# A change to a kernel

A Trainium2 kernel in Tile. Each change is traced through the code before it is run; then its result is given, and at the end why.

## The inputs

From the reference program:

~~~python
D_MODEL = 1024
BATCH = 1
SEQ = 1024
DEPTH = 1
CHUNK = 64
MEM_LEN = 256
CONV_DIM = D_MODEL
CONV_WIDTH = 3
SB_HEADS = 16
SB_HEAD_DIM = 64
SB_DIM = SB_HEADS * SB_HEAD_DIM
SB_BLOCK = 128
X_HEADS = 4
X_HEAD_DIM = 256
X_DIM = X_HEADS * X_HEAD_DIM
N_BRANCH = 3
D_FF = 4 * D_MODEL
EPS = 1e-6
IN_SPLITS = [CONV_DIM, CONV_DIM, CONV_DIM, SB_DIM, SB_DIM, SB_DIM, X_DIM, N_BRANCH * D_MODEL]
IN_COLS = int(sum(IN_SPLITS))
kernel_name = "hybrid_conv_stickbreaking_memxattn_block"
_drawn_inputs = setup_inputs
def setup_inputs(seed: int = 0) -> dict:
    key = jax.random.key(seed)
    ks = jax.random.split(key, 20)
    f32 = jnp.float32
    def nrm(k, shape, fan_in):
        return jax.random.normal(k, shape, f32) * (fan_in ** -0.5)
    def gain(k, shape):
        return 1.0 + 0.02 * jax.random.normal(k, shape, f32)
    L = DEPTH
    return {
        "x": jax.random.normal(ks[0], (BATCH, SEQ, D_MODEL), f32),
        "mem": jax.random.normal(ks[1], (BATCH, MEM_LEN, D_MODEL), f32),
        "g_mix": gain(ks[2], (L, D_MODEL)),
        "g_mem": gain(ks[3], (L, D_MODEL)),
        "w_in": nrm(ks[4], (L, D_MODEL, IN_COLS), D_MODEL),
        "conv_w": nrm(ks[5], (L, CONV_WIDTH, CONV_DIM), CONV_WIDTH),
        "w_conv_out": nrm(ks[6], (L, CONV_DIM, D_MODEL), CONV_DIM),
        "w_sb_out": nrm(ks[7], (L, SB_DIM, D_MODEL), SB_DIM),
        "q_norm_g": gain(ks[8], (L, X_HEAD_DIM)),
        "k_norm_g": gain(ks[9], (L, X_HEAD_DIM)),
        "w_mem_kv": nrm(ks[10], (L, D_MODEL, 2 * X_DIM), D_MODEL),
        "w_x_out": nrm(ks[11], (L, X_DIM, D_MODEL), X_DIM),
        "w_out": nrm(ks[12], (L, D_MODEL, D_MODEL), D_MODEL),
        "g_mlp": gain(ks[13], (L, D_MODEL)),
        "w_up": nrm(ks[14], (L, D_MODEL, D_FF), D_MODEL),
        "w_down": nrm(ks[15], (L, D_FF, D_MODEL), D_FF),
    }
def setup_inputs(seed=0):
    import zlib
    import numpy as np
    out = dict(_drawn_inputs(seed))
    spreads = {}
    factors = {'g_mix': 2.896, 'g_mem': 8.0, 'q_norm_g': 8.0, 'k_norm_g': 8.0, 'g_mlp': 12.154}
    for name, (base, spread) in spreads.items():
        noise = np.random.default_rng([zlib.crc32(name.encode()), seed]).standard_normal(out[name].shape)
        drawn = base * np.exp(spread * noise) if base else spread * noise
        out[name] = __import__('jax').numpy.asarray(drawn.astype(out[name].dtype))
    for name, factor in factors.items():
        out[name] = (out[name] * factor).astype(out[name].dtype)
    return out
~~~

## The kernel

This version passes the check below. Parts that the changes do not touch are left out, as marked.

~~~python
from contextlib import ExitStack
import numpy as np
import concourse.bass as bass
import concourse.tile as tile
from concourse import mybir
from concourse.masks import make_identity
from concourse._compat import with_exitstack
F32 = mybir.dt.float32
F32R = mybir.dt.float32r
AF = mybir.ActivationFunctionType
ALU = mybir.AluOpType
AX = mybir.AxisListType
P = 128
T = 1024
D = 1024
M = 256
KT = D // P
NPAIR = 8
NXH = 4
NM = M // P
# ... lines 21 to 23 left out
C_CONV, C_GMIX, C_GMEM, C_GMLP, C_GQ, C_GK, C_N = 0, 24, 32, 40, 48, 50, 52
CT_H, CT_B, CT_C, CT_Q, CT_K, CT_XQ, CT_G = 0, 8, 16, 24, 32, 48, 56
N_PAGES = 40
def f32v(ap):
    return ap.bitcast(F32)
@with_exitstack
def block_kernel(ctx, tc, x, mem, small, w_in, w_v, w_kv, w_co, w_so, w_xo, w_out, w_up, w_dn, out):
    nc = tc.nc
    const = ctx.enter_context(tc.tile_pool(name="const", bufs=1))
    rawp = ctx.enter_context(tc.tile_pool(name="rawp", bufs=4))
    whlp = ctx.enter_context(tc.tile_pool(name="whlp", bufs=3))
    pgp = ctx.enter_context(tc.tile_pool(name="pgp", bufs=N_PAGES))
    stp = ctx.enter_context(tc.tile_pool(name="stp", bufs=8))
    hpp = ctx.enter_context(tc.tile_pool(name="hpp", bufs=3))
    ps_d = ctx.enter_context(tc.tile_pool(name="ps_d", bufs=3, space=bass.MemoryType.PSUM))
    ps_z = ctx.enter_context(tc.tile_pool(name="ps_z", bufs=2, space=bass.MemoryType.PSUM))
    ps_t = ctx.enter_context(tc.tile_pool(name="ps_t", bufs=2, space=bass.MemoryType.PSUM))
    ps_o = ctx.enter_context(tc.tile_pool(name="ps_o", bufs=1, space=bass.MemoryType.PSUM))
    dram = ctx.enter_context(tc.tile_pool(name="dram", bufs=1, space=bass.MemoryType.DRAM))
    uid = [0]
    def nm(s):
        uid[0] += 1
        return f"{s}_{uid[0]}"
    def page(dt=F32R, shape=(P, 1024)):
        return pgp.tile(list(shape), dt, tag="pg", name=nm("pg"))
    def stat(n):
        return stp.tile([P, n], F32, tag=f"st{n}", name=nm("st"))
    def pd():
        return ps_d.tile([P, 512], F32, tag="d", name=nm("d"))
    def pz():
        return ps_z.tile([P, 512], F32, tag="z", name=nm("z"))
    def pt():
        return ps_t.tile([P, 512], F32, tag="t", name=nm("t"))
    def po():
        return ps_o.tile([P, 512], F32, tag="o", name=nm("o"))
    def load(src):
        raw = rawp.tile([P, 1024], F32, tag="raw", name=nm("raw"))
        nc.sync.dma_start(out=raw, in_=src)
        return raw
    pin = [True]
# ... lines 64 to 69 left out
    def halves(raw, paged=False):
        if paged:
            hl = (page(), page())
        else:
            w = whlp.tile([P, 2, 1024], F32R, tag="whl", name=nm("whl"))
            hl = (w[:, 0, :], w[:, 1, :])
        split_w(raw, hl)
        return hl
    def unit(src, paged=False):
        return halves(load(src), paged)
    def split(src, hi, lo, scale=None):
        if scale is None:
            nc.scalar.copy(hi, src)
            nc.vector.tensor_tensor(out=lo, in0=src, in1=f32v(hi), op=ALU.subtract)
        else:
            nc.scalar.activation(hi, src, AF.Copy, scale=scale)
            nc.vector.scalar_tensor_tensor(
                out=lo, in0=src, scalar=scale, in1=f32v(hi), op0=ALU.mult, op1=ALU.subtract
            )
    def mm3(ps, pairs):
        n = len(pairs)
        for i, ((ah, al), (bh, bl)) in enumerate(pairs):
# ... lines 92 to 94 left out
    def cut(hl, a, b):
        return (hl[0][:, a:b], hl[1][:, a:b])
    ident = const.tile([P, P], F32, name="ident")
    make_identity(nc, ident)
    sm = const.tile([P, C_N], F32, name="sm")
# ... lines 100 to 102 left out
    ones = const.tile([P, 1], F32, name="ones")
# ... lines 104 to 106 left out
    def rstd(ss, n, dim):
        a = stat(n)
        nc.vector.tensor_scalar(
            out=a, in0=ss, scalar1=1.0 / dim, scalar2=EPS, op0=ALU.mult, op1=ALU.add
        )
        r = stat(n)
        nc.gpsimd.tensor_tensor(out=r, in0=a, in1=mhalf[:, 0:n], op=ALU.pow)
        return r
    def normed(src):
        ss = stat(1)
        xn = page(F32)
        nc.scalar.activation(xn, src, AF.Square, accum_out=ss)
# ... lines 119 to 125 stand in the diff
            t = page(F32)
            nc.sync.dma_start(out=t, in_=src[r0 + i * P : r0 + (i + 1) * P, :])
            tiles.append(t)
        return tiles
    def norm_transpose(rows, dst, gcol):
        n = len(rows) * P
        for k in range(KT):
            tp = pt()
            for i, r in enumerate(rows):
                nc.tensor.transpose(tp[:, i * P : (i + 1) * P], r[:, k * P : (k + 1) * P], ident)
            hi, lo = dst(k)
            split(tp[:, 0:n], hi, lo, scale=sm[:, gcol + k : gcol + k + 1])
            yield
    def run(gen):
        for _ in gen:
            pass
    def chain(*gens):
        for g in gens:
            yield from g
    def fill(gen, n):
        for _ in range(n):
            next(gen, None)
    def weave(a, b, n=1):
        for _ in a:
            fill(b, n)
        run(b)
    def mm3_steps(ps, pairs, cuts=2):
        n = len(pairs)
        for i, ((ah, al), (bh, bl)) in enumerate(pairs):
            nc.tensor.matmul(ps, lhsT=ah, rhs=bh, start=i == 0, stop=False)
            nc.tensor.matmul(ps, lhsT=ah, rhs=bl, start=False, stop=False)
            nc.tensor.matmul(ps, lhsT=al, rhs=bh, start=False, stop=i == n - 1)
            if (i + 1) % (n // cuts) == 0:
                yield
# ... lines 160 to 166 stand in the diff
        got = []
# ... lines 168 to 217 stand in the diff
                ps,
                [
                    (cut(mem_t[k], i * P, (i + 1) * P), cut(us[k // 4], (k % 4) * 256, (k % 4) * 256 + 256))
                    for k in range(KT)
                ],
# ... lines 223 to 232 stand in the diff
        for h in range(NXH):
            nc.scalar.activation(
                junk[:, h * 256 : h * 256 + 256],
                kn[i][:, h * 256 : h * 256 + 256],
                AF.Square,
                accum_out=ss[:, h : h + 1],
            )
        r = rstd(ss, 4, 256)
        for h in range(NXH):
# ... lines 242 to 247 stand in the diff
    xrows = load_rows(x, 0, 4)
    mts = [normed(t) for t in mrows]
    mnt = [(page(), page()) for _ in range(2)]
    mem_t = [cut(mnt[k // 4], (k % 4) * M, (k % 4 + 1) * M) for k in range(KT)]
    kv_split(0)
    run(norm_transpose(mts, lambda k: mem_t[k], C_GMEM))
    kv_split(1)
    kv_load(2)
# ... lines 256 to 287 stand in the diff
            for d2 in range(2):
                for i in range(NM):
                    nc.tensor.transpose(
                        tp[:, d2 * M + i * P : d2 * M + (i + 1) * P],
                        kn[i][:, (2 * dp + d2) * P : (2 * dp + d2 + 1) * P],
                        ident,
                    )
            yield
            for d2 in range(2):
# ... lines 297 to 318 stand in the diff
        for tp2 in range(2):
            ps = pz()
            for t2 in range(2):
                t = 4 * th + 2 * tp2 + t2
                mm3(
                    ps[:, t2 * M : t2 * M + M],
                    [(cut(q[d2], t * P, (t + 1) * P), kx(h, d2)) for d2 in range(2)],
                )
            t0 = 4 * th + 2 * tp2
# ... lines 328 to 332 left out
            for t2 in range(2):
                nc.scalar.activation(
# ... lines 335 to 337 left out
                    scale=sc[:, t0 + t2 : t0 + t2 + 1],
# ... lines 339 to 346 left out
    def x_transpose(p):
        pT = (page(), page())
        for i in range(NM):
            tp = pt()
            for t4 in range(4):
                nc.tensor.transpose(tp[:, t4 * P : (t4 + 1) * P], p[:, t4, i * P : (i + 1) * P], ident)
            split(tp, pT[0][:, i * 512 : i * 512 + 512], pT[1][:, i * 512 : i * 512 + 512])
        return pT
    def x_values(h, th, pT):
        for d2 in range(2):
            ps = pd()
            c0 = h * 256 + d2 * P
            mm3(ps, [(cut(vx[i], c0, c0 + P), cut(pT, i * 512, i * 512 + 512)) for i in range(NM)])
            ob = hpp.tile([P, 512], F32, tag="hp", name=nm("ox"))
            nc.scalar.copy(ob, ps)
            nc.gpsimd.dma_start(out=o_scr[1][2 * h + d2][:, th * 512 : th * 512 + 512], in_=ob)
    def v_steps():
        us = [unit(w_v[0, kp], True) for kp in range(4)]
        for cg in range(2):
            un = []
            for j in range(8):
                if cg == 0 and j >= 4:
                    un.append(unit(w_v[1, j - 4], True))
                ps = pd()
                yield from mm3_steps(
# ... lines 372 to 378 stand in the diff
                    ],
                )
                vv = hpp.tile([P, 512], F32, tag="hp", name=nm("vv"))
                nc.scalar.copy(vv, ps)
                nc.gpsimd.dma_start(
# ... lines 384 to 412 stand in the diff
        w = unit(w_in[CT_K + p])
        for th in range(2):
            s = slice(th * 512, th * 512 + 512)
            def done(ps):
                nc.scalar.copy(ka[A, s], ps[A])
                nc.scalar.copy(kb[B, s], ps[B])
                nc.vector.tensor_tensor(out=la[A, s], in0=ps[A], in1=f32v(ka[A, s]), op=ALU.subtract)
                nc.vector.tensor_tensor(out=lb[B, s], in0=ps[B], in1=f32v(kb[B, s]), op=ALU.subtract)
            yield from project_steps(w, th, done)
        for t_, to, from_ in ((ka, B, A), (kb, A, B), (la, B, A), (lb, A, B)):
# ... lines 423 to 425 left out
        for th in range(2):
            s = slice(th * 512, th * 512 + 512)
            def done(ps):
                nc.scalar.copy(qa[A, s], ps[A])
                nc.scalar.copy(qb[B, s], ps[B])
                nc.vector.tensor_tensor(out=qa[B, s], in0=ps[A], in1=f32v(qa[A, s]), op=ALU.subtract)
                nc.vector.tensor_tensor(out=qb[A, s], in0=ps[B], in1=f32v(qb[B, s]), op=ALU.subtract)
            yield from project_steps(w, th, done)
        st.update(q=(qa, qb), k=(ka, kb), kl=(la, lb))
    def sb_v(p):
        raw = load(v_scr[p // 4][:, p % 4, :])
        v = []
        for jh in range(2):
            vt = page(F32R, (P, 4, 2, P))
            to = vt.rearrange("p j h e -> p (j h) e")
            src = raw[:, jh * 512 : jh * 512 + 512].rearrange("p (a e) -> p a e", a=8)
# ... lines 442 to 444 left out
    ROWS = ((A, B), (B, A))
    def sb_weights(st, hd, i):
        q, kh, kl = st["q"][hd], st["k"][hd], st["kl"][hd]
        W = (i + 1) * P
        be, eo = page(F32), page(F32)
# ... lines 450 to 458 left out
        for t_, fill_ in ((eo, 1.0), (be, 0.0)):
            nc.gpsimd.affine_select(
# ... lines 461 to 464 left out
                fill=fill_,
# ... lines 466 to 474 left out
    def sb_transpose(be, i, aT):
        tcol = slice((i % 2) * P, (i % 2) * P + P)
        for c in range(1 + (i >= 4)):
            n = min(4, i + 1 - 4 * c)
            tp = pt()
# ... lines 480 to 483 left out
            for j in range(0, n, 2):
                m_ = min(2, n - j)
                src = tp[:, j * P : (j + m_) * P].rearrange("p (j t) -> p j t", j=m_)
                dst = aT[2 * c + j // 2]
                split(src, dst[:, 0:m_, 0, tcol], dst[:, 0:m_, 1, tcol])
    def sb_values(st, hd, g, aT):
        rows, other = ROWS[hd]
# ... lines 491 to 502 left out
        tmp = hpp.tile([P, 512], F32, tag="hp", name=nm("tmp"))
# ... lines 504 to 508 left out
    def gate_steps(b, d):
        w = unit(w_in[CT_G + 8 * b + d])
        g = page(F32)
        for th in range(2):
            yield from project_steps(
                w,
                th,
# ... lines 516 to 522 stand in the diff
        w = unit(w_in[CT_H + c])
        for th in range(2):
            s = slice(th * 512, th * 512 + 512)
            yield from project_steps(w, th, lambda ps: nc.scalar.copy(ch[:, s], ps))
        w = unit(w_in[CT_C + c])
        for th in range(2):
            s = slice(th * 512, th * 512 + 512)
# ... lines 530 to 564 stand in the diff
        gens = [gate_steps(b, p) for b in range(3)]
        nfill = 12
        if p + 1 < NPAIR:
            gens.insert(2, sb_qk(p + 1, nxt))
            nfill += 8
        else:
            gens.append(conv_steps(0))
            nfill += 9
        more = chain(*gens)
        weight = [i + 4 for i in range(8)]
        total, seen, used = 2 * sum(weight), 0, 0
        for hd in range(2):
            aT = {}
            for i in range(8):
# ... lines 579 to 589 left out
                    todo.append((step[0] + 3, lambda st=st, hd=hd, g=i // 2, aT=aT: sb_values(st, hd, g, aT.pop(g))))
                seen += weight[i]
                goal = nfill * seen // total
                half = (goal - used + 1) // 2
                fill(more, half)
                todo.sort(key=lambda e: e[0])
                flush(0)
# ... lines 597 to 610 stand in the diff
    wo = []
    for b, wsrc in ((0, w_co), (1, w_so), (2, w_xo)):
        ob, ob_next = ob_next, []
        for d in range(KT):
            if b < 2:
                ob_next.append(unit(o_scr[b][d], True))
# ... lines 617 to 622 left out
            for th in range(2):
# ... lines 624 to 628 left out
                else:
                    nc.vector.tensor_tensor(out=g[:, s], in0=ps, in1=g[:, s], op=ALU.mult)
                    nc.vector.tensor_tensor(out=m[d][:, s], in0=m[d][:, s], in1=g[:, s], op=ALU.add)
                if b == 2:
                    t_ = page(F32R, (P, 2, 512))
                    mT[d, th] = (t_[:, 0, :], t_[:, 1, :])
# ... lines 635 to 711 stand in the diff
            wo.append(unit(w_out[ch, len(wo) - 4 * ch], True))
        for t in range(8):
            th, i = t // 4, t % 4
            if ch == 0:
                acc[t] = page(F32)
                nc.sync.dma_start(out=acc[t], in_=x[t * P : (t + 1) * P, :])
            ps = pd()
            steps = mm3_steps(
                ps,
                [
                    (cut(mT[k, th], i * P, (i + 1) * P), cut(wo[4 * ch + k // 2], (k % 2) * 512, (k % 2) * 512 + 512))
                    for k in range(KT)
                ],
# ... lines 725 to 731 stand in the diff
            run(steps)
            nc.vector.tensor_tensor(out=acc[t][:, s], in0=ps, in1=acc[t][:, s], op=ALU.add)
            if ch == 1:
# ... lines 735 to 804 stand in the diff
            vec(fc[:, 1, :], fc[:, 0, :], ALU.subtract, fa[:, 0, :])
            self.put("s1", fc[:, 0, :])
            self.put("s2", fc[:, 1, :])
            vec(fa[:, 1, :], fa[:, 0, :], ALU.subtract, fa[:, 1, :])
            self.put("s3", fa[:, 1, :])
            self.put("12", fb[:, 0, :])
            s4 = self.half()
            vec(s4, fb[:, 0, :], ALU.subtract, fc[:, 1, :])
# ... lines 813 to 864 stand in the diff
    blk, raws, fst, sec, tt = {}, {}, {}, {}, {}
    def block(q, kh, dh):
        got = []
        for kp in range(2):
            t_ = pair()
            nc.sync.dma_start(out=flat(t_), in_=w_dn[kh, dh, q, kp])
# ... lines 871 to 876 left out
        raws[n] = [
            load(f_scr[NAMES[j], q][:, 2 * kp : 2 * kp + 2, :].rearrange("p a b -> p (a b)")) for kp in range(2)
        ]
# ... lines 880 to 885 left out
    def prep(n, kp):
# ... lines 887 to 890 left out
        t_ = tt.get((q, kp))
        if j == 1:
            vec(flat(t_), flat(b[12]), ALU.subtract, flat(b[11]))
        elif j == 2:
            vec(flat(t_), flat(b[22]), ALU.subtract, flat(t_))
        elif j == 4:
            vec(flat(b[12]), flat(b[22]), ALU.subtract, flat(b[12]))
        elif j == 6:
# ... lines 899 to 905 stand in the diff
    prep(0, 1)
    for t in range(8):
        acc[t] = page(F32)
        nc.gpsimd.dma_start(out=acc[t], in_=x_scr[t])
    for n in range(PARTS):
        q, j = divmod(n, 7)
# ... lines 912 to 918 left out
        t0, dh = TO[j]
        s = slice(dh * 512, dh * 512 + 512)
        for i in range(4):
            chain_mm(
# ... lines 923 to 925 left out
                first=j in (0, 1, 5),
                last=j in (3, 5, 6),
# ... lines 928 to 933 left out
def _layout(i):
    def cols(w):
        return w.reshape(8, P, -1, P).transpose(2, 1, 0, 3).reshape(-1, P, 1024)
    def rows(w, cg, n=2):
# ... lines 938 to 941 left out
    w_in = a["w_in"][0]
# ... lines 943 to 962 left out
def kernel(**inputs):
# ... lines 964 to 967 left out
    for name, v in _layout(inputs).items():
        v = np.ascontiguousarray(v)
        arrays[f"in_{name}"] = v
        args.append(
            nc.dram_tensor(f"in_{name}", v.shape, mybir.dt.from_np(v.dtype), kind="ExternalInput").ap()
        )
    args.append(nc.dram_tensor("out_0", (T, D), F32, kind="ExternalOutput").ap())
# ... lines 975 to 978 left out
~~~

## The check

Each version is built for the chip and then run in the instruction-level simulator with its race detector on. The run must end, and the outputs must be finite and agree with the reference within bounds. A version can fail by a data race, a semaphore race, a deadlock, NaN or inf, wrong values, a read of memory that it has not written, or a refusal by the build. The simulator fills memory that was never written with NaN and refuses most reads of bytes that still belong to an earlier tile. Tile gives a tile its slot at its first write; tiles of one tag take their slots in the order in which the code first writes them, while other ready work may be reordered; a deadlock over slots is found when the kernel is built.

## Change 1, to the kernel above

~~~diff
--- before.py
+++ after.py
@@ -119,7 +119,6 @@
         r = rstd(ss, 1, D)
         nc.vector.tensor_scalar_mul(xn, src, r)
         return xn
-    hT = [None] * KT
     def load_rows(src, r0, n):
         tiles = []
         for i in range(n):
@@ -160,7 +159,7 @@
     def project_steps(w, th, done, cuts=2):
         ps = pd()
         yield from mm3_steps(
-            ps, [(cut(w, k * P, (k + 1) * P), cut(hT[k], th * 512, th * 512 + 512)) for k in range(KT)], cuts
+            ps, [(cut(w, k * P, (k + 1) * P), hx(k, th)) for k in range(KT)], cuts
         )
         done(ps)
     def project(w, th):
@@ -168,50 +167,206 @@
         for _ in project_steps(w, th, got.append):
             pass
         return got[0]
-    def x_dst(th):
-        def dst(k):
-            if hT[k] is None:
-                hT[k] = (page(), page())
-            return cut(hT[k], th * 512, th * 512 + 512)
-        return dst
-    xq_w = {}
-    def xq_half(h, st, d2, th, cuts=2):
-        if th == 0:
-            if (h, d2) not in xq_w:
-                xq_w[h, d2] = unit(w_in[CT_XQ + 2 * h + d2])
-            st["q"][d2] = (page(), page())
-            st["sq"][d2] = page(F32)
-        def done(ps):
-            s = slice(th * 512, th * 512 + 512)
-            nc.scalar.activation(st["sq"][d2][:, s], ps, AF.Square)
-            q = st["q"][d2]
-            split(ps, q[0][:, s], q[1][:, s], scale=sm[:, C_GQ + d2 : C_GQ + d2 + 1])
-            if d2 == 1:
-                sq = st["sq"]
-                nc.gpsimd.tensor_tensor(out=sq[0][:, s], in0=sq[0][:, s], in1=sq[1][:, s], op=ALU.add)
-        yield from project_steps(xq_w[h, d2], th, done, cuts)
-    def xq_scale(st):
-        sq = st["sq"]
-        pss = pt()
-        for t in range(8):
-            nc.tensor.matmul(
-                pss[:, t : t + 1], lhsT=sq[0][:, t * P : (t + 1) * P], rhs=ones, start=True, stop=True
-            )
-        r = rstd(pss[:, 0:8], 8, 256)
-        st["sc"], st["nsc"] = stat(8), stat(8)
-        nc.vector.tensor_scalar_mul(st["sc"], r, 1.0 / 16.0)
-        nc.vector.tensor_scalar_mul(st["nsc"], r, -1.0 / 16.0)
-    def xq_new():
-        return {"q": [None, None], "sq": [None, None]}
+    order = tc.keep_in_program_order
+    def vec(out, a, op, b):
+        order(nc.vector.tensor_tensor(out=out, in0=a, in1=b, op=op))
+    def act(out, in_, f=AF.Copy, **kw):
+        order(nc.scalar.activation(out, in_, f, **kw))
+    def flat(t):
+        return t.rearrange("p a b -> p (a b)")
+    def pair(dt=F32):
+        return page(dt, (P, 2, 512))
+    def split_o(src, hi, lo):
+        act(hi, src)
+        vec(lo, src, ALU.subtract, f32v(hi))
+    def split_pair(t):
+        hi, lo = pair(F32R), pair(F32R)
+        split_o(flat(t), flat(hi), flat(lo))
+        return [(hi[:, j, :], lo[:, j, :]) for j in range(2)]
+    def whl_pair(src):
+        w = whlp.tile([P, 2, 1024], F32R, tag="whl", name=nm("whl"))
+        split_o(src, w[:, 0, :], w[:, 1, :])
+        return [cut((w[:, 0, :], w[:, 1, :]), j * 512, j * 512 + 512) for j in range(2)]
+    def chain_mm(ps, a, b, first=False, last=False):
+        n = len(a)
+        for i, ((ah, al), (bh, bl)) in enumerate(zip(a, b)):
+            go = dict(skip_group_check=not first)
+            m_ = nc.tensor.matmul(ps, lhsT=ah, rhs=bh, start=first and i == 0, stop=False, **go)
+            if i == 0:
+                order(m_)
+            nc.tensor.matmul(ps, lhsT=ah, rhs=bl, start=False, stop=False, **go)
+            nc.tensor.matmul(ps, lhsT=al, rhs=bh, start=False, stop=i == n - 1, **go)
+    class Seconds:
+        def __init__(self, gcol, keep=None):
+            self.gcol, self.keep = gcol, keep
+            self.h = {n: [None] * 4 for n in ("11", "21", "12", "22", "t1", "t2", "t3", "t4")}
+            self.raw, self.new, self.p22 = [None] * 4, [None] * 4, None
+        def tile(self, rows, k, dst):
+            tp = pt()
+            for i, r in enumerate(rows):
+                nc.tensor.transpose(tp[:, i * P : (i + 1) * P], r[:, k * P : (k + 1) * P], ident)
+            nc.scalar.activation(dst, tp, AF.Copy, scale=sm[:, self.gcol + k : self.gcol + k + 1])
+        def first(self, rows):
+            for kk in range(4):
+                raw = self.raw[kk] = pair()
+                for j in range(2):
+                    self.tile(rows, kk + 4 * j, raw[:, j, :])
+                    yield
+                hi, lo = pair(F32R), pair(F32R)
+                split(flat(raw), flat(hi), flat(lo))
+                self.h["11"][kk], self.h["21"][kk] = ((hi[:, j, :], lo[:, j, :]) for j in range(2))
+        def second_a(self, rows, kk):
+            r0, r1, ta = self.raw[kk], pair(), pair()
+            for j in range(2):
+                self.tile(rows, kk + 4 * j, r1[:, j, :])
+            if self.keep:
+                nc.gpsimd.dma_start(out=self.keep[kk // 2][:, kk % 2, :], in_=r1[:, 0, :])
+            vec(ta[:, 0, :], r1[:, 0, :], ALU.subtract, r0[:, 0, :])
+            vec(ta[:, 1, :], r1[:, 1, :], ALU.subtract, ta[:, 0, :])
+            self.h["t1"][kk], self.h["t2"][kk] = split_pair(ta)
+            vec(r0[:, 0, :], r1[:, 1, :], ALU.subtract, r1[:, 0, :])
+            vec(r0[:, 1, :], r0[:, 1, :], ALU.subtract, ta[:, 1, :])
+            self.new[kk] = r1
+        def second_b(self, kk):
+            self.h["t3"][kk], self.h["t4"][kk] = split_pair(self.raw[kk])
+            if kk % 2 == 0:
+                self.p22 = pair(F32R), pair(F32R)
+            j = kk % 2
+            self.h["22"][kk] = tuple(t_[:, j, :] for t_ in self.p22)
+            split_o(self.new[kk][:, 1, :], *self.h["22"][kk])
+    def col4(w):
+        return [cut(w, kk * P, kk * P + P) for kk in range(4)]
+    class Unit:
+        def __init__(self, s1, s2, sec):
+            self.s1_, self.s2_, self.h = s1, s2, sec.h
+        def load(self):
+            self.r1 = load(self.s1_)
+            self.r2 = load(self.s2_)
+        def w1(self):
+            self.a11, self.a12 = whl_pair(self.r1)
+        def w2(self):
+            self.sa = pair()
+            a21, a22 = self.r2[:, 0:512], self.r2[:, 512:1024]
+            vec(self.sa[:, 1, :], a21, ALU.add, a22)
+            vec(self.sa[:, 0, :], self.sa[:, 1, :], ALU.subtract, self.r1[:, 0:512])
+            self.s2, self.s1 = whl_pair(flat(self.sa))
+        def w3(self):
+            sb = pair()
+            vec(sb[:, 0, :], self.r1[:, 0:512], ALU.subtract, self.r2[:, 0:512])
+            vec(sb[:, 1, :], self.r1[:, 512:1024], ALU.subtract, self.sa[:, 0, :])
+            self.s3, self.s4 = whl_pair(flat(sb))
+        def w4(self):
+            w = pair(F32R)
+            self.a22 = (w[:, 0, :], w[:, 1, :])
+            split_o(self.r2[:, 512:1024], *self.a22)
+        def half(self):
+            return hpp.tile([P, 512], F32, tag="hp", name=nm("xh"))
+        def p1(self):
+            self.a, self.x0 = pd(), self.half()
+            chain_mm(self.a, col4(self.a11), self.h["11"], first=True)
+            act(self.x0, self.a)
+        def p2(self):
+            c = pz()
+            chain_mm(c, col4(self.a12), self.h["21"], first=True, last=True)
+            vec(self.dst(0, 0), c, ALU.add, self.x0)
+            self.post(0, 0)
+        def p6(self):
+            chain_mm(self.a, col4(self.s2), self.h["t2"])
+            self.xu = pair()
+            act(self.xu[:, 0, :], self.a)
+        def p5(self):
+            self.c = pz()
+            chain_mm(self.c, col4(self.s1), self.h["t1"], first=True)
+            act(self.xu[:, 1, :], self.c)
+        def p7(self):
+            chain_mm(self.a, col4(self.s3), self.h["t3"])
+            vec(self.dst(1, 1), self.a, ALU.add, self.xu[:, 1, :])
+            self.post(1, 1)
+        def p3(self):
+            chain_mm(self.c, col4(self.s4), self.h["22"], last=True)
+            vec(self.dst(0, 1), self.c, ALU.add, self.xu[:, 0, :])
+            self.post(0, 1)
+        def p4(self):
+            chain_mm(self.a, col4(self.a22), self.h["t4"], last=True)
+            self.direct(self.a)
+        tiles = None
+        def dst(self, i, j):
+            if self.tiles is None:
+                self.tiles = [None, None]
+            if self.tiles[i] is None:
+                self.tiles[i] = pair()
+            return self.tiles[i][:, j, :]
+        def post(self, i, j):
+            pass
+        def direct(self, a):
+            act(self.dst(1, 0), a)
+        def fin(self):
+            pass
+    def drive(U, extra):
+        extra = iter(extra)
+        def ex():
+            next(extra, lambda: None)()
+        NU = len(U)
+        U[0].load()
+        U[1].load()
+        U[0].w1()
+        U[1].w1()
+        for u in range(2):
+            ex()
+            U[u].p1()
+            ex()
+            U[u].p2()
+            U[u].w2()
+        for u in range(2):
+            ex()
+            U[u].p6()
+            ex()
+            U[u].p5()
+        for u in range(NU):
+            un = U[u]
+            nx = U[u + 1] if u + 1 < NU else None
+            if u == 0:
+                un.w3()
+            if u < 2:
+                un.w4()
+            else:
+                un.p1()
+                U[u - 1].fin()
+                un.w3()
+                un.p2()
+                un.w4()
+            if u + 2 < NU:
+                U[u + 2].load()
+            if u >= 2:
+                un.p6()
+                un.p5()
+            if u >= 1 and nx:
+                nx.w1()
+            un.p7()
+            if u == 0:
+                nx.w3()
+            elif nx:
+                nx.w2()
+            un.p3()
+            un.p4()
+            if u == 0:
+                un.fin()
+        U[NU - 1].fin()
+    q_scr = [[dram.tile([P, 1024], F32, name=f"qscr_{h}_{d2}") for d2 in range(2)] for h in range(NXH)]
+    u_scr = [dram.tile([P, 1024], F32, name=f"uscr_{c}") for c in range(KT)]
+    kv_scr = [[dram.tile([P, 1024], F32, name=f"kvscr_{n}_{i}") for i in range(NM)] for n in range(2)]
+    h12_scr = [dram.tile([P, 2, 512], F32, name=f"h12scr_{i}") for i in range(2)]
+    sec_h = Seconds(C_GMIX, h12_scr)
+    def hx(k, th):
+        return sec_h.h[("11", "12", "21", "22")[2 * (k // 4) + th]][k % 4]
     kv_w = {}
     def kv_load(cg):
         kv_w[cg] = [load(w_kv[cg, kp]) for kp in range(2)]
     def kv_split(cg):
-        if cg not in kv_w:
-            kv_load(cg)
-        kv_w[cg] = [halves(r, True) for r in kv_w[cg]]
+        kv_w[cg] = [halves(r, kp == 1) for kp, r in enumerate(kv_w[cg])]
     def kv(cg):
         us = kv_w.pop(cg)
+        to = kn if cg < 4 else vr
         for i in range(NM):
             ps = pd()[:, 0:256]
             yield from mm3_steps(
@@ -223,10 +378,7 @@
                 4,
             )
             c0 = (cg % 4) * 256
-            if cg < 4:
-                nc.scalar.copy(kn[i][:, c0 : c0 + 256], ps)
-            else:
-                split(ps, vx[i][0][:, c0 : c0 + 256], vx[i][1][:, c0 : c0 + 256])
+            nc.scalar.copy(to[i][:, c0 : c0 + 256], ps)
     def k_norm(i):
         ss = stat(4)
         junk = page(F32)
@@ -242,6 +394,7 @@
             nc.vector.tensor_scalar_mul(
                 kn[i][:, h * 256 : h * 256 + 256], kn[i][:, h * 256 : h * 256 + 256], r[:, h : h + 1]
             )
+        nc.gpsimd.dma_start(out=kv_scr[0][i], in_=kn[i])
     mrows = load_rows(mem, 0, NM)
     kv_load(0)
     kv_load(1)
@@ -256,32 +409,104 @@
     kn = [page(F32) for _ in range(NM)]
     run(kv(0))
     rows0 = [normed(t) for t in xrows]
+    kv_load(3)
     run(kv(1))
-    xq_raw = [load(w_in[CT_XQ + d2]) for d2 in range(2)]
     xrows = load_rows(x, 512, 4)
     kv_split(2)
-    kv2 = kv(2)
-    for k, _ in enumerate(norm_transpose(rows0, x_dst(0), C_GMIX)):
-        fill(kv2, 1)
-        if k in (2, 5):
-            xq_w[0, k // 3] = halves(xq_raw[k // 3])
-    run(kv2)
-    st0 = xq_new()
-    run(xq_half(0, st0, 0, 0))
+    weave(sec_h.first(rows0), kv(2))
     kv_split(3)
+    kv_load(4)
     rows1 = [normed(t) for t in xrows]
-    run(xq_half(0, st0, 1, 0))
-    kv_split(4)
-    weave(norm_transpose(rows1, x_dst(1), C_GMIX), kv(3))
-    vx = [(page(), page()) for _ in range(NM)]
-    kv_split(5)
-    run(kv(4))
+    run(kv(3))
+    kv_load(5)
     for i in range(NM):
         k_norm(i)
-    run(xq_half(0, st0, 0, 1))
-    kv_split(6)
-    run(kv(5))
+    del kn
+    vr = [page(F32) for _ in range(NM)]
+    for kk in range(4):
+        kv_split(4 + kk)
+        steps = kv(4 + kk)
+        fill(steps, 4)
+        if kk + 6 < 8:
+            kv_load(kk + 6)
+        sec_h.second_a(rows1, kk)
+        run(steps)
+    for i in range(NM):
+        nc.gpsimd.dma_start(out=kv_scr[1][i], in_=vr[i])
+    pin[0] = False
+    class QUnit(Unit):
+        def __init__(self, h):
+            super().__init__(w_in[CT_XQ + 2 * h], w_in[CT_XQ + 2 * h + 1], sec_h)
+            self.to = q_scr[h]
+        def fin(self):
+            for i in range(2):
+                nc.gpsimd.dma_start(out=self.to[i], in_=flat(self.tiles[i]))
+    def tap(c, j):
+        return sm[:, C_CONV + 3 * c + j : C_CONV + 3 * c + j + 1]
+    def taps(c, prod, cv, act, stt):
+        act(cv, prod, AF.Copy, scale=tap(c, 2))
+        for j in (1, 2):
+            stt(
+                out=cv[:, j:1024],
+                in0=prod[:, 0 : 1024 - j],
+                scalar=tap(c, 2 - j),
+                in1=cv[:, j:1024],
+                op0=ALU.mult,
+                op1=ALU.add,
+            )
+    class HUnit(Unit):
+        def __init__(self, c):
+            super().__init__(w_in[CT_H + c], w_in[CT_H + c + 1], sec_h)
+    class CUnit(Unit):
+        def __init__(self, c, hu):
+            super().__init__(w_in[CT_C + c], w_in[CT_C + c + 1], sec_h)
+            self.c0, self.hu = c, hu
+        def fin(self):
+            self.cv = []
+            for i in range(2):
+                prod = flat(self.tiles[i])
+                vec(prod, prod, ALU.mult, flat(self.hu.tiles[i]))
+                cv = flat(self.hu.tiles[i])
+                taps(self.c0 + i, prod, cv, act, lambda **kw: order(nc.vector.scalar_tensor_tensor(**kw)))
+                self.cv.append(cv)
+            self.tiles = self.hu.tiles = None
+    class BUnit(Unit):
+        def __init__(self, c, cu):
+            super().__init__(w_in[CT_B + c], w_in[CT_B + c + 1], sec_h)
+            self.c0, self.cu = c, cu
+        def fin(self):
+            for i in range(2):
+                b = flat(self.tiles[i])
+                vec(b, b, ALU.mult, self.cu.cv[i])
+                nc.gpsimd.dma_start(out=u_scr[self.c0 + i], in_=b)
+            self.cu.cv = self.tiles = None
+    units = [QUnit(h) for h in range(NXH)]
+    for c in range(2, KT, 2):
+        hu = HUnit(c)
+        cu = CUnit(c, hu)
+        units += [hu, cu, BUnit(c, cu)]
+    drive(units, [lambda kk=kk: sec_h.second_b(kk) for kk in range(4)])
+    h12 = [load(t.rearrange("p a b -> p (a b)")) for t in h12_scr]
+    kn = [page(F32) for _ in range(NM)]
+    for i in range(NM):
+        nc.sync.dma_start(out=kn[i], in_=kv_scr[0][i])
+    for kk in range(4):
+        if kk % 2 == 0:
+            p12 = pair(F32R), pair(F32R)
+        j = kk % 2
+        sec_h.h["12"][kk] = tuple(t_[:, j, :] for t_ in p12)
+        split_o(h12[kk // 2][:, j * 512 : j * 512 + 512], *sec_h.h["12"][kk])
+    o_scr = [
+        [dram.tile([P, 1024], F32, name=f"oscr_{b}_{k}") for k in range(KT)] for b in range(2)
+    ]
+    g_scr = [
+        [dram.tile([P, 1024], F32, name=f"gscr_{b}_{k}") for k in range(KT)] for b in range(3)
+    ]
+    v_scr = [dram.tile([P, 4, 1024], F32, name=f"vscr_{c}") for c in range(2)]
     kx_t = [(page(), page()) for _ in range(2)]
+    def kx(h, d2):
+        dt_ = 2 * h + d2
+        return cut(kx_t[dt_ // 4], (dt_ % 4) * M, (dt_ % 4 + 1) * M)
     def k_transpose():
         for dp in range(4):
             tp = pt()
@@ -297,22 +522,28 @@
                 hi, lo = kx(dp, d2)
                 split(tp[:, d2 * M : d2 * M + M], hi, lo, scale=sm[:, C_GK + d2 : C_GK + d2 + 1])
             yield
-    def kx(h, d2):
-        dt_ = 2 * h + d2
-        return cut(kx_t[dt_ // 4], (dt_ % 4) * M, (dt_ % 4 + 1) * M)
-    weave(k_transpose(), xq_half(0, st0, 1, 1, 8))
-    kv_split(7)
-    run(kv(6))
-    xq_scale(st0)
-    run(kv(7))
-    pin[0] = False
-    o_scr = [
-        [dram.tile([P, 1024], F32, name=f"oscr_{b}_{k}") for k in range(KT)] for b in range(2)
-    ]
-    g_scr = [
-        [dram.tile([P, 1024], F32, name=f"gscr_{b}_{k}") for k in range(KT)] for b in range(3)
-    ]
-    v_scr = [dram.tile([P, 4, 1024], F32, name=f"vscr_{c}") for c in range(2)]
+    def xq_load(h):
+        return {"raw": [load(q_scr[h][d2]) for d2 in range(2)]}
+    def xq_split(st):
+        st["q"] = [(page(), page()) for _ in range(2)]
+        sq = [page(F32) for _ in range(2)]
+        for d2 in range(2):
+            raw = st["raw"][d2]
+            nc.scalar.activation(sq[d2], raw, AF.Square)
+            split(raw, *st["q"][d2], scale=sm[:, C_GQ + d2 : C_GQ + d2 + 1])
+        nc.gpsimd.tensor_tensor(out=sq[0], in0=sq[0], in1=sq[1], op=ALU.add)
+        st["sq"] = sq[0]
+    def xq_scale(st):
+        sq = st["sq"]
+        pss = pt()
+        for t in range(8):
+            nc.tensor.matmul(
+                pss[:, t : t + 1], lhsT=sq[:, t * P : (t + 1) * P], rhs=ones, start=True, stop=True
+            )
+        r = rstd(pss[:, 0:8], 8, 256)
+        st["sc"], st["nsc"] = stat(8), stat(8)
+        nc.vector.tensor_scalar_mul(st["sc"], r, 1.0 / 16.0)
+        nc.vector.tensor_scalar_mul(st["nsc"], r, -1.0 / 16.0)
     def x_scores(h, st, th):
         q, sc, nsc = st["q"], st["sc"], st["nsc"]
         p = page(F32, (P, 4, M))
@@ -372,7 +603,7 @@
                     ps,
                     [
                         (
-                            cut(hT[k], j * P, (j + 1) * P),
+                            cut(hx(k, j // 4), (j % 4) * P, (j % 4) * P + P),
                             cut(us[k // 2], (k % 2) * 512, (k % 2) * 512 + 512),
                         )
                         for k in range(KT)
@@ -384,29 +615,6 @@
                     out=v_scr[cg][:, :, j * P : (j + 1) * P], in_=vv.rearrange("p (a e) -> p a e", a=4)
                 )
             us = un
-    vgen = v_steps()
-    for h in range(NXH):
-        if h + 1 < NXH:
-            st1 = xq_new()
-            more = chain(*(xq_half(h + 1, st1, d2, th) for d2 in range(2) for th in range(2)))
-        else:
-            st1, more = None, vgen
-        p0 = x_scores(h, st0, 0)
-        fill(more, 2)
-        p1 = x_scores(h, st0, 1)
-        fill(more, 2)
-        t0 = x_transpose(p0)
-        fill(more, 1)
-        x_values(h, 0, t0)
-        fill(more, 1)
-        t1 = x_transpose(p1)
-        fill(more, 2)
-        if st1:
-            run(more)
-            xq_scale(st1)
-        x_values(h, 1, t1)
-        st0 = st1
-    run(vgen)
     A, B = slice(0, 64), slice(64, 128)
     def sb_qk(p, st):
         ka, kb, la, lb = page(), page(), page(), page()
@@ -516,7 +724,7 @@
                 lambda ps: nc.scalar.activation(g[:, th * 512 : th * 512 + 512], ps, AF.Sigmoid),
             )
         nc.gpsimd.dma_start(out=g_scr[b][d], in_=g)
-    u = []
+    u0 = []
     def conv_steps(c):
         prod = page(F32)
         ch = page(F32)
@@ -530,35 +738,58 @@
             yield from project_steps(
                 w, th, lambda ps: nc.vector.tensor_tensor(out=prod[:, s], in0=ps, in1=ch[:, s], op=ALU.mult)
             )
-        cv = page(F32)
-        def tap(j):
-            return sm[:, C_CONV + 3 * c + j : C_CONV + 3 * c + j + 1]
-        nc.scalar.activation(cv, prod, AF.Copy, scale=tap(2))
-        for j in (1, 2):
-            nc.vector.scalar_tensor_tensor(
-                out=cv[:, j:1024],
-                in0=prod[:, 0 : 1024 - j],
-                scalar=tap(2 - j),
-                in1=cv[:, j:1024],
-                op0=ALU.mult,
-                op1=ALU.add,
-            )
+        cv = ch
+        taps(c, prod, cv, nc.scalar.activation, nc.vector.scalar_tensor_tensor)
         w = unit(w_in[CT_B + c])
-        hl = (page(), page())
+        if c == 0:
+            u0.append((page(), page()))
         for th in range(2):
             s = slice(th * 512, th * 512 + 512)
             def done(ps):
                 nc.vector.tensor_tensor(out=cv[:, s], in0=ps, in1=cv[:, s], op=ALU.mult)
-                split(cv[:, s], hl[0][:, s], hl[1][:, s])
+                if c == 0:
+                    split(cv[:, s], u0[0][0][:, s], u0[0][1][:, s])
+                else:
+                    nc.gpsimd.dma_start(out=u_scr[c][:, s], in_=cv[:, s])
             yield from project_steps(w, th, done)
-        u.append(hl)
     nxt = {}
-    run(sb_qk(0, nxt))
+    vgen = v_steps()
+    fill(vgen, 17)
+    st0 = xq_load(0)
+    vr = [load(kv_scr[1][i]) for i in range(NM)]
+    weave(k_transpose(), vgen)
+    vx = [halves(r, True) for r in vr]
+    xq_split(st0)
+    more = chain(sb_qk(0, nxt), conv_steps(1))
+    fill(more, 1)
+    xq_scale(st0)
+    st1 = None
+    for h in range(NXH):
+        if h + 1 < NXH:
+            st1 = xq_load(h + 1)
+        p0 = x_scores(h, st0, 0)
+        fill(more, 1)
+        p1 = x_scores(h, st0, 1)
+        fill(more, 1)
+        t0 = x_transpose(p0)
+        fill(more, 1)
+        x_values(h, 0, t0)
+        if h + 1 < NXH:
+            xq_split(st1)
+        fill(more, 1)
+        t1 = x_transpose(p1)
+        fill(more, 1)
+        if h + 1 < NXH:
+            xq_scale(st1)
+        x_values(h, 1, t1)
+        st0 = st1
+    run(more)
     todo = []
     def flush(n):
         while todo and todo[0][0] <= step[0] - n:
             todo.pop(0)[1]()
     step = [0]
+    u = []
     for p in range(NPAIR):
         st, nxt = nxt, {}
         st.update(p=p)
@@ -597,14 +828,17 @@
                 fill(more, goal - used - half)
                 used = goal
                 step[0] += 1
+                if p == NPAIR - 1 and hd == 1 and i in (3, 5, 6, 7):
+                    u.append(unit(u_scr[1 + len(u)], True))
         if p + 1 < NPAIR:
             run(more)
     while todo:
         todo.pop(0)[1]()
         fill(more, 1)
+    while len(u) < KT - 1:
+        u.append(unit(u_scr[1 + len(u)], True))
     run(more)
-    for c in range(1, KT):
-        run(conv_steps(c))
+    u = u0 + u
     m = []
     mT = {}
     ob_next = u
@@ -635,77 +869,13 @@
                     split(m[d][:, s], t_[:, 0, :], t_[:, 1, :])
     acc = [None] * 8
     rows = []
+    sec_f = Seconds(C_GMLP)
     x_scr = [dram.tile([P, 1024], F32, name=f"xscr_{t}") for t in range(8)]
     f_scr = {
         (n, q): dram.tile([P, 4, 512], F32, name=f"fscr_{n}_{q}")
         for n in ("11", "12", "22", "s1", "s2", "s3", "s4")
         for q in range(NQ)
     }
-    order = tc.keep_in_program_order
-    def vec(out, a, op, b):
-        order(nc.vector.tensor_tensor(out=out, in0=a, in1=b, op=op))
-    def act(out, in_, f=AF.Copy, **kw):
-        order(nc.scalar.activation(out, in_, f, **kw))
-    def flat(t):
-        return t.rearrange("p a b -> p (a b)")
-    def pair(dt=F32):
-        return page(dt, (P, 2, 512))
-    def split_o(src, hi, lo):
-        act(hi, src)
-        vec(lo, src, ALU.subtract, f32v(hi))
-    def split_pair(t):
-        hi, lo = pair(F32R), pair(F32R)
-        split_o(flat(t), flat(hi), flat(lo))
-        return [(hi[:, j, :], lo[:, j, :]) for j in range(2)]
-    def whl_pair(src):
-        w = whlp.tile([P, 2, 1024], F32R, tag="whl", name=nm("whl"))
-        split_o(src, w[:, 0, :], w[:, 1, :])
-        return [cut((w[:, 0, :], w[:, 1, :]), j * 512, j * 512 + 512) for j in range(2)]
-    def chain_mm(ps, a, b, first=False, last=False):
-        n = len(a)
-        for i, ((ah, al), (bh, bl)) in enumerate(zip(a, b)):
-            go = dict(skip_group_check=not first)
-            m_ = nc.tensor.matmul(ps, lhsT=ah, rhs=bh, start=first and i == 0, stop=False, **go)
-            if i == 0:
-                order(m_)
-            nc.tensor.matmul(ps, lhsT=ah, rhs=bl, start=False, stop=False, **go)
-            nc.tensor.matmul(ps, lhsT=al, rhs=bh, start=False, stop=i == n - 1, **go)
-    h2 = {n: [None] * 4 for n in ("11", "21", "22", "t1", "t2", "t3", "t4")}
-    h2_raw = [None] * 4
-    def h2_tile(rows, k, dst):
-        tp = pt()
-        for i, r in enumerate(rows):
-            nc.tensor.transpose(tp[:, i * P : (i + 1) * P], r[:, k * P : (k + 1) * P], ident)
-        nc.scalar.activation(dst, tp, AF.Copy, scale=sm[:, C_GMLP + k : C_GMLP + k + 1])
-    def h2_first(rows):
-        for kk in range(4):
-            h2_raw[kk] = pair()
-            for j in range(2):
-                h2_tile(rows, kk + 4 * j, h2_raw[kk][:, j, :])
-                yield
-            hi, lo = pair(F32R), pair(F32R)
-            split(flat(h2_raw[kk]), flat(hi), flat(lo))
-            h2["11"][kk], h2["21"][kk] = ((hi[:, j, :], lo[:, j, :]) for j in range(2))
-    h2_new = [None] * 4
-    h2_t12 = [None] * 4
-    def h2_second_a(rows, kk):
-        r0, r1, ta = h2_raw[kk], pair(), pair()
-        for j in range(2):
-            h2_tile(rows, kk + 4 * j, r1[:, j, :])
-        vec(ta[:, 0, :], r1[:, 0, :], ALU.subtract, r0[:, 0, :])
-        vec(ta[:, 1, :], r1[:, 1, :], ALU.subtract, ta[:, 0, :])
-        h2["t1"][kk], h2["t2"][kk] = split_pair(ta)
-        vec(r0[:, 0, :], r1[:, 1, :], ALU.subtract, r1[:, 0, :])
-        vec(r0[:, 1, :], r0[:, 1, :], ALU.subtract, ta[:, 1, :])
-        h2_new[kk] = r1
-    h2_22 = [None] * 2
-    def h2_second_b(kk):
-        h2["t3"][kk], h2["t4"][kk] = split_pair(h2_raw[kk])
-        if kk % 2 == 0:
-            h2_22[:] = pair(F32R), pair(F32R)
-        j = kk % 2
-        h2["22"][kk] = tuple(t_[:, j, :] for t_ in h2_22)
-        split_o(h2_new[kk][:, 1, :], *h2["22"][kk])
     for ch in range(2):
         s = slice(ch * 512, ch * 512 + 512)
         while len(wo) < 4 * ch + 4:
@@ -725,7 +895,7 @@
                 4,
             )
             if ch == 1 and t == 5:
-                more = h2_first(rows[0:4])
+                more = sec_f.first(rows[0:4])
             if ch == 1 and t >= 5:
                 for _ in steps:
                     fill(more, 1)
@@ -735,70 +905,20 @@
                 rows.append(normed(acc[t]))
                 nc.gpsimd.dma_start(out=x_scr[t], in_=acc[t])
     run(more)
-    def col4(w):
-        return [cut(w, kk * P, kk * P + P) for kk in range(4)]
-    class Unit:
+    class FUnit(Unit):
         def __init__(self, u):
+            super().__init__(w_up[u], w_up[16 + u], sec_f)
             self.u = u
-        def load(self, both=True):
-            self.r1 = load(w_up[self.u])
-            if both:
-                self.r2 = load(w_up[16 + self.u])
-        def w1(self):
-            self.a11, self.a12 = whl_pair(self.r1)
-        def w2(self):
-            self.sa = pair()
-            a21, a22 = self.r2[:, 0:512], self.r2[:, 512:1024]
-            vec(self.sa[:, 1, :], a21, ALU.add, a22)
-            vec(self.sa[:, 0, :], self.sa[:, 1, :], ALU.subtract, self.r1[:, 0:512])
-            self.s2, self.s1 = whl_pair(flat(self.sa))
-        def w3(self):
-            sb = pair()
-            vec(sb[:, 0, :], self.r1[:, 0:512], ALU.subtract, self.r2[:, 0:512])
-            vec(sb[:, 1, :], self.r1[:, 512:1024], ALU.subtract, self.sa[:, 0, :])
-            self.s3, self.s4 = whl_pair(flat(sb))
-        def w4(self):
-            w = pair(F32R)
-            self.a22 = (w[:, 0, :], w[:, 1, :])
-            split_o(self.r2[:, 512:1024], *self.a22)
-        def relu2(self, t_):
+        def post(self, i, j):
+            t_ = self.dst(i, j)
             act(t_, t_, AF.Relu)
             act(t_, t_, AF.Square)
-        def half(self):
-            return hpp.tile([P, 512], F32, tag="hp", name=nm("xh"))
-        def p1(self, bank):
-            self.a, self.x0 = bank(), self.half()
-            chain_mm(self.a, col4(self.a11), h2["11"], first=True)
-            act(self.x0, self.a)
-        def p2(self):
-            self.fa = pair()
-            c = pz()
-            chain_mm(c, col4(self.a12), h2["21"], first=True, last=True)
-            vec(self.fa[:, 0, :], c, ALU.add, self.x0)
-            self.relu2(self.fa[:, 0, :])
-        def p6(self):
-            chain_mm(self.a, col4(self.s2), h2["t2"])
-            self.xu = pair()
-            act(self.xu[:, 0, :], self.a)
-        def p5(self):
-            self.c = pz()
-            chain_mm(self.c, col4(self.s1), h2["t1"], first=True)
-            act(self.xu[:, 1, :], self.c)
-        def p7(self):
-            self.fb = pair()
-            chain_mm(self.a, col4(self.s3), h2["t3"])
-            vec(self.fb[:, 1, :], self.a, ALU.add, self.xu[:, 1, :])
-            self.relu2(self.fb[:, 1, :])
-        def p3(self):
-            chain_mm(self.c, col4(self.s4), h2["22"], last=True)
-            vec(self.fa[:, 1, :], self.c, ALU.add, self.xu[:, 0, :])
-            self.relu2(self.fa[:, 1, :])
-        def p4(self):
-            chain_mm(self.a, col4(self.a22), h2["t4"], last=True)
-            act(self.fb[:, 0, :], self.a, AF.Relu)
-            act(self.fb[:, 0, :], self.fb[:, 0, :], AF.Square)
-        def sums(self):
-            fa, fb, fc = self.fa, self.fb, pair()
+        def direct(self, a):
+            t_ = self.dst(1, 0)
+            act(t_, a, AF.Relu)
+            act(t_, t_, AF.Square)
+        def fin(self):
+            (fa, fb), fc = self.tiles, pair()
             self.put("11", fa[:, 0, :])
             self.put("22", fb[:, 1, :])
             vec(fc[:, 0, :], fa[:, 1, :], ALU.add, fb[:, 1, :])
@@ -813,52 +933,12 @@
             self.put("s4", s4)
         def put(self, n, t_):
             nc.gpsimd.dma_start(out=f_scr[n, self.u // 4][:, self.u % 4, :], in_=t_)
-    NU = 16
-    U = [Unit(u) for u in range(NU)]
     late = rows[4:8]
-    U[0].load()
-    U[1].load()
-    U[0].w1()
-    U[1].w1()
-    for u in range(2):
-        h2_second_a(late, 2 * u)
-        U[u].p1(pd)
-        h2_second_a(late, 2 * u + 1)
-        U[u].p2()
-        U[u].w2()
-    for u in range(2):
-        h2_second_b(2 * u)
-        U[u].p6()
-        h2_second_b(2 * u + 1)
-        U[u].p5()
-    for u in range(NU):
-        un = U[u]
-        nx = U[u + 1] if u + 1 < NU else None
-        if u < 2:
-            un.w3()
-            un.w4()
-        else:
-            un.p1(pd)
-            U[u - 1].sums()
-            un.w3()
-            un.p2()
-            un.w4()
-        if u >= 1 and u + 1 < NU or u == 0:
-            if u + 2 < NU:
-                U[u + 2].load()
-        if u >= 2:
-            un.p6()
-            un.p5()
-        if u >= 1 and nx:
-            nx.w1()
-        un.p7()
-        if u >= 1 and nx:
-            nx.w2()
-        un.p3()
-        un.p4()
-        if u == 0:
-            un.sums()
-    U[NU - 1].sums()
+    drive(
+        [FUnit(u) for u in range(16)],
+        [lambda kk=kk: sec_f.second_a(late, kk) for kk in range(4)]
+        + [lambda kk=kk: sec_f.second_b(kk) for kk in range(4)],
+    )
     NAMES = ("11", "s1", "s2", "s4", "s3", "12", "22")
     TO = ((0, 0), (4, 1), (0, 1), (0, 1), (4, 1), (0, 0), (4, 0))
     PARTS = 7 * NQ
@@ -899,7 +979,7 @@
             vec(flat(t_), flat(b[21]), ALU.subtract, flat(t_))
         src = {0: b.get(11), 1: t_, 2: t_, 3: b.get(22), 4: b.get(12), 5: b.get(21), 6: t_}[j]
         sec.setdefault(n, []).extend(split_pair(src))
-        fst.setdefault(n, []).extend(whl_pair(raws[n][kp]))
+        fst.setdefault(n, []).extend(whl_pair(raws[n][kp]) if kp == 0 else split_pair(raws[n][kp].rearrange("p (a b) -> p a b", a=2)))
     fetch(0)
     fetch(1)
     prep(0, 0)
~~~

### Trace

1. Hunks in order.
- `hT`, `x_dst` and `xq_half` go; `project_steps` and `v_steps` read `hx(k, th)`.
- The block-product helpers move up as `Seconds`, `Unit` and `drive`. New DRAM tiles: `q_scr`, `u_scr`, `kv_scr`, `h12_scr`. Tags touched: `pg` (40 slots), `raw` (4), `whl` (3), `hp` (3), `d`, `z`, `t`.
- `kv_split` puts kp 0 in `whl` and kp 1 in pages; `kv` writes `kn` or `vr`; `k_norm` stores `kn`.
- The prologue is reordered; 13 units (4 Q, then H, C, B for c = 2, 4, 6) run through `drive`; "12" and `kn` are reloaded.
- `xq_load`, `xq_split` and `xq_scale` work from `q_scr`.
- `conv_steps` sets `cv = ch` and serves only c = 0 and 1.
- The cross-attention loop moves; `u` is reloaded from `u_scr`.
- The MLP uses `FUnit` and `drive`; `prep` uses pages for kp 1.

2. Is the block algebra right for `w_in` columns? With s1 = a21+a22, s2 = s1−a11, t1 = B12−B11 and t2 = B22−t1, bank `a` accumulates P1, P6, P7, P4 and bank `c` accumulates P5, P3, exactly as in the removed MLP text. `tiles[0]` holds column tile `s1_` over tokens 0 to 1023 and `tiles[1]` holds `s2_`. `cols(w)` lays a tile out as k·128 + column, so 0:512 is k = 0..3, matching `col4` and `tile(rows, kk + 4*j)`. `QUnit` gives d2 = 0, 1 and `HUnit(2)` gives c = 2, 3. `hx(5, 0)` picks index 2, "21", entry 1, which is feature tile 5 for the early tokens. The mapping agrees.

3. Is "12" written before it is read? `second_a` stores `r1[:, 0, :]` to `keep[kk // 2][:, kk % 2, :]` for kk = 0..3, filling both tiles. No `Unit` method reads "12". It is split after `drive`, ahead of `fill(vgen, 17)`, which is its first reader.

4. Does `second_b` come early enough with only four extras? The first four calls to `ex()` sit before U0.p1, U0.p2, U1.p1 and U1.p2, so "t3", "t4" and "22" exist long before p7. All four `second_a` calls precede `drive`.

5. `whl` in `drive`, three slots, first-write order: U0.w1, U1.w1, U0.w2. U0.w1 is free after U0.p2, so U1.w2 gets a slot. U0.w3 follows with U0.w2 and U1.w2 already read by p6 and p5. In trip u = 0, `nx.w3()` after p7 holds U0.w3 (until p3) and U1.w3, two slots. In trip 1, U2.w1 and U2.w2 join U1.w3: three. In trip 2, `un.w3()` needs U1.w3, released by U1.p3 of trip 1. In a middle trip `nx.w1()` comes after p2 and p5 freed two slots. No fourth tile is ever live.

6. `raw` in `drive`, four slots. U0 and U1 take all four; earlier kv raws are released by `kv_split(7)`. U2.load follows U0.w3 and w4, the last readers of U0's raws. In trip 1, U3.load follows U1.w4, with U1.w3 done in trip 0. The pattern repeats to u = 10, where U12 loads.

7. `raw` in the prologue. Loads 0, 1 fill four slots; `kv_load(2)` follows both splits. `kv_load(3)` takes the slots of group 1 or 0. `kv_load(4)` follows `kv_split(3)`; `kv_load(5)` needs group 3's slots, already split. `kv_load(kk + 6)` follows `kv_split(4 + kk)`. Every group 0..7 is loaded before its split. The text between `load_rows(mem…)` and `kv_load(2)` is printed; `split_w` is left out.

8. `raw` around `vgen`. `fill(vgen, 17)` covers cg 0 (8 × 2 yields) and one yield of cg 1, so all eight `w_v` units are issued. `xq_load(0)` and `vr` then hold four raws. The rest of `vgen` loads nothing, since `unit` sits under `cg == 0`. `halves` and `xq_split(st0)` release them. In the h loop `st1` holds two, leaving two for `unit`, each split at once.

9. Pages during `drive`. `sec_h`: "11"/"21" 8 pages, t1/t2 8, t3/t4 8, "22" 4, which is 28. Before `second_b`: 16 + 4 `raw` + 4 `new` = 24, plus 4 in flight. Worst case is a B unit at trip u: H tiles reused as `cv` (2), C tiles (2, freed at `U[u-1].fin()`), `sa`, `sb`, a22, `xu`, own tiles (2), next `sa`. In a C trip: H tiles 2, own 2, `xu`, a22, `nx.sa` is 7, giving 35. At the start of a B trip: H 2, C 2, `sa`, `sb` 6, giving 34. The count stays under 40.

10. Pages in the kk loop. At kk = 3: `mnt` 4, `rows1` 4, `vr` 2, kv pages 2, "11"/"21" 8, `raw` 4, `new` 4, t1/t2 8, `ta` 1, total 37. `kn` was stored and left. Under 40.

11. Pages after `drive`. `hx` holds 8 + 4 + 4 = 16, as `hT` did. With `vgen` at cg 0: 16 + `kn` 2 + `us` 8 + `un` 8 = 34. In the weave: 16 + 2 + 8 + `kx_t` 4 = 30. In the h loop: 16 + 4 + `vx` 4 + `q` 8 + `sq` 2 + `p` 2 + `pT` up to 4 = 40 at most before `more`; `pT` t0 is released by `x_values(h, 0)` and p0 by its transpose before `xq_split(st1)`, so the real figure there is 16+4+4+4+1 (p1)+4+2 = 35.

12. Add `more`. `sb_qk` has 2 projections × 2 halves × 2 yields = 8 yields. Fill 1 precedes the loop; fills 2 to 5 come before `xq_split(st1)` of h = 0. The first `done` writes ka, kb, la, lb on fill 3: 39. `qa`, `qb` are first written in the `done` resumed at fill 7, during h = 1. At `xq_split` of h = 0 the count is 39, which fits. After it, sq[1] is released: 38; t1 adds 2: 40, and p1 is then freed. This fits exactly.

13. h = 1. Base: 16+4+4 = 24, q1 4, `nxt` 4, then 6 after fill 7: 34. p0, p1: 36; t0: 38; p0 and t0 freed: 35. Fills 7 to 10 precede the split: 7 and 8 finish the q projection, fill 9 ends `sb_qk` and yields first in `conv_steps(1)`, fill 10 yields again; `ch` is first written at fill 11. `xq_split(st1)` needs q 4 + sq 2: 41. Is this a cycle? Order of first writes: sq[0], q0 hi, lo, sq[1], q1 hi, lo. The old `q` of h = 1 is last read by `x_scores(h, st0, 1)`, already issued. Steps 11 and 12 therefore overcounted by 4: at the split, old `q` is free, giving 37 here and 35 in step 12.

14. h = 2 and 3. Base 24 + `nxt` 6 + `ch`, `prod` 2 = 32. q 4, p0, p1: 38; old q freed; t0: 36; at the split p1 + 6: 39; then sq[1] is freed, and t1 gives 40 with q 4, sq 1, p1 1. It fits, with no spare page. Lines 423 to 425 and 328 to 346 are left out.

15. `cv = ch`. `prod` is complete before `act(cv, prod, …)` overwrites `ch`, whose reads in the product precede it on the same tile. In `CUnit.fin`, `hu.tiles` are complete since H.p4 of two trips earlier.

16. `u_scr`. c = 1 is written in halves by `conv_steps(1)`, c = 2..7 by `BUnit.fin`, including the final `U[NU - 1].fin()`. Reads cover 1..7; `u0` is filled by `run(more)` before `u = u0 + u`. In the last pair, four units add 8 pages at i = 3, 5, 6, 7 to 16 + 8 + `u0` 2 + conv 2; head 0's q, k, kl are free by then, and `aT` is left out, so the total cannot be formed.

17. `prep` with kp 1 in pages adds 2 pages a part and eases `whl`; `split_pair` returns the same two halves.

18. No certain fault appears. The possible one is a slot deadlock on `pg` at h = 2 or in the last pair, or from `order` chains; the printed count reaches 40 without exceeding it. The riskiest new access, `hx` reading "12", is closed by `split_o(h12[kk // 2][…], *sec_h.h["12"][kk])` ahead of `fill(vgen, 17)`. The forecast is a pass.

Verdict before the run: it passes the check (chance of passing: 62 in 100).

### Result

The version passed the check. It also gave the right result on a Trainium2 chip.

## Why change 1 passed

A near version deadlocked:

~~~text
DeadlockException: Deadlock detected!
Tile t_439_2959 (needed by I-2960, InstMatmult from kernel.py::515) is waiting for a slot of tag 't' of pool 'ps_t' (bufs=2); all of that tag's slots are held by t_427_2873, t_433_2916.
Tile raw_429_2881 (needed by I-2882, InstDMACopy from kernel.py::61) is waiting for a slot of tag 'raw' of pool 'rawp' (bufs=4); all of that tag's slots are held by raw_423_2865, raw_424_2867, raw_425_2869, raw_426_2871.
Tile d_448_3064 (needed by I-3065, InstMatmult from kernel.py::154) is waiting for a slot of tag 'd' of pool 'ps_d' (bufs=3); all of that tag's slots are held by d_441_2967, d_444_3004, d_446_3036.
[cut]
~~~

From that version to this one:

~~~diff
--- before.py
+++ after.py
@@ -755,5 +755,5 @@
     nxt = {}
     vgen = v_steps()
-    fill(vgen, 12)
+    fill(vgen, 17)
     st0 = xq_load(0)
     vr = [load(kv_scr[1][i]) for i in range(NM)]
~~~

The place that decided it was the four-slot `raw` tag. `xq_load(0)` and `vr = [load(kv_scr[1][i]) ...]` take all four slots. Their readers, `halves(r, True)` and `xq_split(st0)`, come after `weave(k_transpose(), vgen)`, so `vgen` must load nothing inside the weave.

`v_steps` yields twice per `j` and loads a unit at j = 4..7 of cg 0. `fill(vgen, 17)` passes all of cg 0. `fill(vgen, 12)` stops after j = 5 and leaves two loads.

The deciding rule comes from the check's statement, not from a skill page: tiles of one tag are first written in code order. In the near version raw_429_2881, by the name counter the j = 6 load, waits while raw_423_2865 to raw_426_2871, the four loads above, hold every slot. Their readers write `pg` pages that are ordered behind the pages of the j = 6 unit, and those pages need raw_429_2881. That closes the cycle.

The other printed waits likely follow from it. The `t` tiles cannot drain into `kx_t`, whose pages are first written after that unit's pages. The `d` tiles of cg 1 need `us = un`.

The last load is issued by step 15, so a fill of 15 would also clear it (not run). This version gave the right result on a chip.

The trace in hindsight. The forecast was right. Step 8 decided it, though step 18 ranked the "12" read as riskiest instead of `raw`.

Step 12, "fills 2 to 5 come before": fills 2 to 4. Step 13, "Fills 7 to 10 precede the split": 7 to 9. Step 14, "at the split p1 + 6: 39": `prod` is first written at fill 15, after the h = 2 split, so 38; for h = 2 the base of 32 is likewise 31, "p0, p1: 38" is 37 and "t0: 36" is 35. Its "h = 2 and 3" is false for the split, since h = 3 has none. The 40 at t1 of h = 2 stands.

Step 9, "Worst case is a B unit": its own count for a C trip, 35, is above the 34 it gives for B. Trip 0 is higher still: `nx.w3()` finds 28 pages of `sec_h`, three result tiles, U1's `sa`, two `xu` and U0's a22, and its `sb` makes 36, still under 40.

Steps 7, 14 and 16 rested on left-out lines. The build settles the `pg` and `order` deadlock doubts.

To carry over. When loads are moved early and fill every slot of a tag until readers further down, count the yields of each generator woven in between and check that it has already issued all its loads of that tag. Check also whether those readers write tiles of a tag that is ordered behind the waiting load's own outputs.
